# A change to a kernel

A Trainium2 kernel in raw Bass. Each change is traced through the code before it is run; then its result is given, and at the end why.

## The inputs

From the reference program:

~~~python
D_MODEL = 1024
BATCH = 1
SEQ = 256
DEPTH = 1
GRID_W = 64
CTX_LEN = 256
N_MIXERS = 2
M_HEADS = 4
M_DV = D_MODEL // M_HEADS
M_DK = M_DV // 2
M_CHUNK = 128
M_PROJ = 2 * M_HEADS * M_DK + 2 * M_HEADS * M_DV + 4 * M_HEADS
F_GROUPS = 8
F_GROUP_DIM = D_MODEL // F_GROUPS
FFN_DIM = 2816
CONV_W = 3
EPS = 1e-6
PLE_DIM = 256
MIX_WIDTH = D_MODEL
GDN_WIDTH = D_MODEL // 2
GDN_HEAD_DIM = 128
GDN_HEADS = GDN_WIDTH // GDN_HEAD_DIM
FOX_WIDTH = MIX_WIDTH - GDN_WIDTH
FOX_HEAD_DIM = 64
FOX_HEADS = FOX_WIDTH // FOX_HEAD_DIM
CONV_WIDTH = 4
CHUNK = 64
Q_BLOCK = 128
D_FF = -(-8 * D_MODEL // (3 * 256)) * 256
IN_SIZES = [3 * GDN_WIDTH, GDN_WIDTH, GDN_HEADS, GDN_HEADS, 3 * FOX_WIDTH, FOX_HEADS]
D_IN = sum(IN_SIZES)
IN_SPLITS = [sum(IN_SIZES[:i + 1]) for i in range(len(IN_SIZES) - 1)]
_drawn_inputs = setup_inputs
def setup_inputs(seed=0):
    out = dict(first_inputs(seed))
    for name, value in second_inputs(seed + 1).items():
        if name != "x":
            out[name + "_2"] = value
    return out
def setup_inputs(seed=0):
    import zlib
    import numpy as np
    out = dict(_drawn_inputs(seed))
    spreads = {}
    factors = {'ffn_conv_b': 6.832, 'ple_norm_w_2': 4.374}
    for name, (base, spread) in spreads.items():
        noise = np.random.default_rng([zlib.crc32(name.encode()), seed]).standard_normal(out[name].shape)
        drawn = base * np.exp(spread * noise) if base else spread * noise
        out[name] = __import__('jax').numpy.asarray(drawn.astype(out[name].dtype))
    for name, factor in factors.items():
        out[name] = (out[name] * factor).astype(out[name].dtype)
    return out
~~~

## The kernel

This version passes the check below. Parts that the changes do not touch are left out, as marked.

~~~python
from contextlib import ExitStack
import concourse.bass as bass
from concourse import mybir
F32 = mybir.dt.float32
F32R = mybir.dt.float32r
ALU = mybir.AluOpType
ACT = mybir.ActivationFunctionType
AX_X = mybir.AxisListType.X
P = 128
T = 256
TT = T // P
D = 1024
KD = D // P
ADA_BANKS = (0, 1, 4, 4)
MOD_COL = 256
CTX_BANKS = (2, 3, 5, 6)
CTX_ORDER = (2, 3, 0, 1)
NB = 512
EPS = 1e-6
RING = 3
GROUP = 2048
MH, DK, DV = 4, 128, 256
FF = 2816
KF = FF // P
PAIRS = KF // 2
ROUND = 3
ROUNDS = PAIRS // ROUND
GRID_W = 64
# ... lines 29 to 31 left out
FH, FD = 8, 64
# ... lines 33 to 39 stand in the diff
def plan_groups(I):
    groups, split, at = [], [], {}
    def add(w, k0, nk, c0, ncol, consumer="split"):
        if consumer == "split":
            split.append(len(groups))
        groups.append((w[k0 * P:(k0 + nk) * P, c0:c0 + ncol].rearrange("(k p) n -> p k n", p=P), nk, ncol, consumer))
    def block(name, w, c0, nk=KD, ada_after=()):
# ... lines 47 to 58 left out
        for _ in range(count):
# ... lines 60 to 79 left out
        tiles("up", I["ffn_up_w"][0], FF + 2 * j * P)
        tiles("up", I["ffn_up_w"][0], 2 * j * P)
# ... lines 82 to 84 left out
        tiles("gdn", w_in, 2 * j * P)
# ... lines 86 to 95 left out
    for j in range(PAIRS):
        tiles("gate_up", I["w_gate_up_2"][0], 2 * j * P)
# ... lines 98 to 105 stand in the diff
def two_blocks(nc, I, out):
    groups, split, at = plan_groups(I)
# ... lines 108 to 110 left out
    with ExitStack() as ctx:
        sems = {}
        def S(name):
            if name not in sems:
                sems[name] = ctx.enter_context(nc.semaphore(name))
            return sems[name]
        FAMILY = {
            "ss": (("norm1", 4), ("head", 8), ("post1", 8), ("post2", 8), ("gdn", 8), ("norm4", 4), ("norm5", 4),
# ... lines 119 to 125 stand in the diff
        for kind in ("conv_mid", "conv_done", "silu_ready", "act_hi_ready", "act_lo"):
# ... lines 127 to 130 left out
        SS = {"norm1": 0, "head": 4, "post1": 12, "norm2": 16, "post2": 20, "norm3": 24, "l2": 28, "gdn": 44,
              "norm4": 52, "norm5": 56, "final": 60}
        def base(kind, name):
            before = 0
            for stage, n in FAMILY[kind]:
                if stage == name:
                    return before
                before += n
        def sb(scope, name, shape, dt=F32):
            return scope.enter_context(nc.sbuf_tensor(name, shape, dt))
        ps = ctx.enter_context(nc.psum_tensor("ps", [P, 8, NB], F32))
        raw = sb(ctx, "raw", [P, RING, GROUP])
        w_hi = sb(ctx, "w_hi", [P, RING, GROUP], F32R)
        w_lo = sb(ctx, "w_lo", [P, RING, GROUP], F32R)
        x = sb(ctx, "x", [P, TT, D])
        full = sb(ctx, "full", [P, KD, T])
        yg = full[:].rearrange("p k t -> p (k t)").rearrange("p (t n) -> p t n", t=TT)
        h_hi = sb(ctx, "h_hi", [P, KD, T], F32R)
        h_lo = sb(ctx, "h_lo", [P, KD, T], F32R)
# ... lines 150 to 155 left out
        diag = sb(ctx, "diag", [P, 2 * TT, P])
# ... lines 157 to 160 left out
        for name, src in VEC:
# ... lines 162 to 165 left out
        cols_row = sb(ctx, "cols", [P, n_col + 2])
        cols, row_of = cols_row[:, 0:n_col], cols_row[:, n_col:n_col + 2]
        def pcol(name, k):
            return cols[:, bass.ds(col[name] + k, 1)]
        c_rows = sb(ctx, "c_rows", [2 * KD, P])
        cpad = sb(ctx, "cpad", [P, KD, 32])
        mod = sb(ctx, "mod", [P, 2 * KD, 2])
        mod2 = sb(ctx, "mod2", [P, 2 * KD])
        mhalf = sb(ctx, "mhalf", [P, 16])
        ss = sb(ctx, "ss", [P, 64])
        rstd = sb(ctx, "rstd", [P, 64])
        wg_parts = sb(ctx, "wg_parts", [P, KD, 32], F32R)
        gate_rows = sb(ctx, "gate_rows", [32, 2 * T])
        fold = sb(ctx, "fold", [32, 16])
        junk = sb(ctx, "junk", [P, D])
        mw = sb(ctx, "mw", [64, 2, 2, T], F32R)
        with ExitStack() as b1:
            gp = sb(b1, "gp", [P, 2, D])
            gp1, gp2 = gp[:, 0], gp[:, 1]
# ... lines 185 to 187 left out
            with ExitStack() as mx:
# ... lines 189 to 222 left out
                k_ctx = sb(mx, "k_ctx", [P, TT, NB])
                mod_sums, mod_rows = k_ctx[:, 0, :], k_ctx[0:2 * KD, 1, 0:P]
                bias = sb(mx, "bias", [P, 2, NB])
                wg = sb(mx, "wg", [P, KD, 16])
                gate = sb(mx, "gate", [P, 2 * TT, 16])
                gate_v = gate[:].rearrange("p t (d x h) -> p (t d) x h", d=2, x=2)
                lf = sb(mx, "lf", [P, 2 * TT * 2, MH])
                sp1 = sb(mx, "sp1", [P, 2 * TT * 2, MH])
                b_col = sb(mx, "b_col", [P, TT * 2, MH])
                u_col = sb(mx, "u_col", [P, TT * 2, MH])
                gs_col = sb(mx, "gs_col", [P, TT * 2, MH])
                ws_col = sb(mx, "ws_col", [P, TT * 2, MH])
                emt = sb(mx, "emt", [P, TT * 2, MH])
                sel = sb(mx, "sel", [64, MH, P], F32R)
                sel_f = r4[0:64, 0:MH * P].rearrange("p (h n) -> p h n", h=MH)
            with ExitStack() as fs:
                act_hi = sb(fs, "act_hi", [P, KF, T], F32R)
# ... lines 240 to 245 stand in the diff
            inv = r5f[:, 0:1024].rearrange("p (a i) -> p a i", i=P)
# ... lines 247 to 268 left out
            r6 = sb(b2, "r6", [P, 4, 3 * P])
# ... lines 270 to 285 left out
        with ExitStack() as b3:
            act2_hi = sb(b3, "act2_hi", [P, KF, T], F32R)
# ... lines 288 to 297 stand in the diff
        raw_in = [S(f"raw_in{i}") for i in range(RING)]
        hi_ready, lo_ready, group_used = S("hi_ready"), S("lo_ready"), S("group_used")
        ada1_used, ada2_used = S("ada1_used"), S("ada2_used")
        ada1_in = [S(f"ada1_in{i}") for i in range(len(ada_home))]
        def raw_view(g):
            _, nk, ncol, _ = groups[g]
            return raw[:, g % RING, :nk * ncol].rearrange("p (k n) -> p k n", k=nk)
        def part_view(part, s):
            _, nk, ncol, _ = groups[split[s]]
# ... lines 307 to 312 stand in the diff
            with eng.Fori(0, ROUNDS) as r:
# ... lines 314 to 319 left out
            def link(ins):
                count[0] += 1
                ins.then_inc(S(name), 1)
                eng.wait_ge(S(name), count[0])
# ... lines 324 to 326 left out
        def _(sp):
            sp.dma_start(c_rows[0:KD, :], I["c"][0].rearrange("(k p) -> k p", p=P)).then_inc(S("c_in"), 16)
            def load(g):
                if g >= RING:
                    old = g - RING
                    consumer = groups[old][3]
                    if consumer == "ada2":
                        sp.wait_ge(ada2_used, ada2.index(old) + 1)
                    else:
                        sp.wait_ge(lo_ready, split.index(old) + 1)
                sp.dma_start(raw_view(g), groups[g][0]).then_inc(raw_in[g % RING], 16)
# ... lines 338 to 393 left out
                pool.tensor_tensor(rstd[:, c0:c0 + n], s, mhalf[:, 0:n], ALU.pow).then_inc(S("rstd"), 1)
# ... lines 395 to 460 left out
            def post_norm(post, norm):
                for t in range(TT):
                    pool.wait_ge(S("ss"), base("ss", post) + 3 * (t + 1))
                    rms_scale(post, SS[post] + t, 1, halves=True)
                    pool.wait_ge(S("ss"), base("ss", post) + 3 * (t + 1) + 2)
                    rms_scale(norm, SS[norm] + t, 1, halves=True)
# ... lines 467 to 522 left out
        def _(act):
            s_next = [0]
            def hi_until(n):
                while s_next[0] < min(n, n_split):
                    s = s_next[0]
                    raw_arrived(act, split[s])
                    if s >= RING:
                        act.wait_ge(group_used, s - RING + 1)
                    act.copy(part_view(w_hi, s), raw_view(split[s])).then_inc(hi_ready, 1)
                    s_next[0] += 1
# ... lines 533 to 537 left out
            def load(dst, src, sem_name):
                act.dma_start(dst, src).then_inc(S(sem_name), 16)
            n_sums = [0]
            def sum_sq(src, c, width=D):
                n_sums[0] += 1
                act.activation(junk[:, 0:src.shape[-1]], src, ACT.Square, scale=width ** -0.5, accum_out=ss[:, c:c + 1]).then_inc(S("ss"), 1)
                act.wait_ge(S("ss"), n_sums[0])
# ... lines 545 to 560 stand in the diff
                hi_until(done + 2)
            def hi_T(name, banks, scale, shift=None, pairs=range(KD // 2)):
                for i in pairs:
                    act.wait_ge(S("tr"), base("tr", name) + i + 1)
                    for k in (2 * i, 2 * i + 1):
                        src = ps[:, banks[i], k % 2 * T:(k % 2 + 1) * T]
                        if shift is None:
                            ins = act.activation(h_hi[:, k, :], src, ACT.Copy, scale=scale(k))
                        else:
                            ins = act.activation(h_hi[:, k, :], src, ACT.Identity, scale=scale(k), bias=shift(k))
                        ins.then_inc(S("hi"), 1)
# ... lines 572 to 708 left out
            for h in range(MH):
                head_squares(h)
                if h == 1:
                    act.wait_ge(S("ada_sum"), 2)
                    act.copy(mod_sums, ps[:, 2, :]).then_inc(S("mods_out"), 1)
                    act.wait_ge(S("mods_out"), 3)
                    for j in range(4):
                        load(mod_rows[4 * j:4 * j + 4, :], mod_sums[32 * j:32 * j + 1, :].rearrange("o (k p) -> o k p", p=P), "small_in")
# ... lines 717 to 724 stand in the diff
                j = ROUND * r + u
                act.wait_ge(group_used, U0 + 2 * j + 1)
# ... lines 727 to 733 stand in the diff
                act.activation(cv[:, u], cv[:, u], ACT.Silu).then_inc(S("silu_ready"), 1)
                hi_ahead(U0 + 4, r, u)
                act.wait_ge(S("act_full"), ROUND + j + 1)
# ... lines 737 to 743 stand in the diff
            load(wsm[:, :, 8:16], I["w_in_2"][0][:, f0:f0 + FH].rearrange("(k p) n -> p k n", p=P), "small_in")
            load(gprm[:, 0:4], I["dt_bias_2"][0].partition_broadcast(P), "small_in")
# ... lines 746 to 751 stand in the diff
            act.copy(wg_parts[:, :, 0:16], wsm[:]).then_inc(S("wg_hi"), 1)
            def gdn_mid(j, ahead=True):
                s = at["gdn"][j]
# ... lines 755 to 761 stand in the diff
            def gdn_silu(j):
                for f in (2 * j, 2 * j + 1):
                    act.wait_ge(S("conv2_done"), f + 1)
                    act.activation(r5[:, f, :], r5[:, f, :], ACT.Silu).then_inc(S("conv2_silu"), 1)
# ... lines 766 to 773 left out
            def fsum_out(i):
                act.wait_ge(S("fsum_mm"), i + 1)
                act.activation(neg_c[:, 2 * i:2 * i + 2, :], ps[:, 7, :].rearrange("p (b t) -> p b t", b=2), ACT.Copy,
                               scale=-1.0).then_inc(S("neg_c_out"), 1)
# ... lines 778 to 789 left out
            def bank_out(dst, bank, want, func=None):
                if func is None:
                    act.copy(dst, ps[:, bank, :]).then_inc(S(want), 1)
                else:
                    act.activation(dst, ps[:, bank, :], func).then_inc(S(want), 1)
# ... lines 795 to 806 left out
            hi_until(at["gdn"][2] + 4)
            gdn_silu(2)
            gdn_mid(3)
            gdn_silu(3)
            token_squares(0)
            token_squares(1)
            fsum_out(1)
# ... lines 814 to 827 left out
            def v_out(t):
                g0 = at["fox_v"][0]
# ... lines 830 to 911 left out
            hi_until(at["att_out"][0] + 5)
# ... lines 913 to 919 stand in the diff
            hi_until(V0 + 3)
            def gate_up_step(r, u):
                j = ROUND * r + u
                act.wait_ge(group_used, V0 + 2 * j + 1)
                act.wait_ge(S("act_full"), base("act_full", "gate_up") + j + 1)
# ... lines 925 to 928 left out
                act.wait_ge(S("act_full"), base("act_full", "gate_up") + ROUND + j + 1)
# ... lines 930 to 946 stand in the diff
                for t in range(TT):
                    i = TT * n + t
                    if t == 1:
                        act.wait_ge(group_used, done + 2 * n)
                    elif n == 0:
                        act.wait_ge(S("ple_mm"), 1)
# ... lines 953 to 968 left out
        def _(dve):
# ... lines 970 to 990 left out
            def lo_until(n):
                while s_next[0] < min(n, n_split):
                    s = s_next[0]
                    while a_next[0] < len(ada2) and ada2[a_next[0]] < split[s]:
                        ada2_group()
                    dve.wait_ge(hi_ready, s + 1)
                    dve.tensor_tensor(part_view(w_lo, s), raw_view(split[s]), part_view(w_hi, s).bitcast(F32),
                                      ALU.subtract).then_inc(lo_ready, 1)
                    s_next[0] += 1
# ... lines 1000 to 1004 left out
            def lo_part(lo, src, hi, want):
                dve.tensor_tensor(lo, src, hi.bitcast(F32), ALU.subtract).then_inc(S(want), 1)
            def transposed(name, banks, scale, shift=None, pairs=range(KD // 2)):
                for k in range(2 * pairs.start, 2 * pairs.stop):
# ... lines 1009 to 1015 left out
                    ins.then_inc(S("hT"), 1)
            def diagonal(name, t, count):
# ... lines 1018 to 1030 stand in the diff
                    for n in range(2):
                        c = slice(n * NB, (n + 1) * NB)
                        r = SS[post] + t
# ... lines 1034 to 1046 stand in the diff
            def first_diagonals(c):
                dve.wait_ge(S("rstd"), c + 1)
                for t in (TT * c, TT * c + 1):
                    dve.tensor_scalar(diag[:, t, :], ident[:], rstd[:, t:t + 1], None, ALU.mult).then_inc(S("diag"), 1)
# ... lines 1051 to 1224 left out
                    dve.tensor_tensor(gain[:, c], gain[:, c], ps[:, bank + n, :], ALU.mult).then_inc(S("mods_out"), 1)
# ... lines 1226 to 1255 left out
            link(dve.tensor_tensor(mod2[:], ps[:, 7, 0:2 * KD], bias2, ALU.add))
# ... lines 1257 to 1267 stand in the diff
                j = ROUND * r + u
                for f in range(2):
# ... lines 1270 to 1276 stand in the diff
                    dve.scalar_tensor_tensor(rows[:, :, :-1], src[:, :, 1:], pcol("conv_w", 2 * KF + k), rows[:, :, :-1],
                                             ALU.mult, ALU.add).then_inc(S("conv_done"), 1)
# ... lines 1279 to 1285 stand in the diff
                lo_part(act_lo[:, pair, :], actf[:, u], act_hi[:, pair, :], "act_lo")
            rounds(dve, up_step)
            s_next[0] = U0 + 2 * PAIRS + 3
            lo_until(at["down"][1] + 2)
# ... lines 1290 to 1296 stand in the diff
                lo_until(at["gdn"][j] + 3)
# ... lines 1298 to 1304 stand in the diff
                            link(ins)
# ... lines 1306 to 1363 left out
            def bank(b):
                return heads(ps[:, b, :])
# ... lines 1366 to 1473 left out
                    dve.tensor_tensor(x[:, t, c], x[:, t, c], ps[:, OUT_BANKS[n][t], :], ALU.add).then_inc(S("x_upd"), 1)
            for t in range(TT):
                diagonal("norm4", t, base("rstd", "norm4") + t + 1)
            dve.sem_inc(S("act_full"), ROUND)
# ... lines 1478 to 1480 left out
            def gate_up_step(r, u):
                j = ROUND * r + u
# ... lines 1483 to 1506 stand in the diff
                    c = slice(n * NB, (n + 1) * NB)
                    dve.wait_ge(S("sig_ready"), i + 1)
                    link(dve.tensor_tensor(pgate[:, t, c], pgate[:, t, c], sig[:, i % 2, :], ALU.mult))
                    dve.tensor_tensor(x[:, t, c], x[:, t, c], pgate[:, t, c], ALU.add).then_inc(S("x_upd"), 1)
                    dve.wait_ge(S("x_upd"), 16 + i + 1)
                    dve.tensor_tensor(pgate[:, t, c], x[:, t, c], gp3[:, c], ALU.mult).then_inc(S("gained"), 1)
# ... lines 1513 to 1519 left out
        def _(pe):
            def mm3(dst, left, right, first, last):
                (l_hi, l_lo), (r_hi, r_lo) = left, right
                pe.matmul(dst, l_hi, r_hi, start=first, stop=False)
                pe.matmul(dst, l_hi, r_lo, start=False, stop=False)
                return pe.matmul(dst, l_lo, r_hi, start=False, stop=last)
            def weights(s):
                pe.wait_ge(lo_ready, s + 1)
                return part_view(w_hi, s), part_view(w_lo, s)
            def token_group(s, g0, nk, source, ready=None):
                a_hi, a_lo, t, bank = source
                hi, lo = part_view(w_hi, s), part_view(w_lo, s)
                tok = slice(t * P, (t + 1) * P)
                k0 = 4 * (s - g0)
                for i, k in enumerate(range(k0, min(k0 + 4, nk))):
                    if ready is not None:
                        ready(k, t)
# ... lines 1537 to 1573 stand in the diff
                    if after_first is not None and s == g0:
                        after_first()
                if tail:
                    for i, source in enumerate(sources):
                        for s in (last - 1, last):
                            weights(s)
# ... lines 1580 to 1585 stand in the diff
                s, r = in_round(s, r)
                pe.wait_ge(lo_ready, s + 1 + 2 * ROUND * r)
                hi, lo = part_view(w_hi, s), part_view(w_lo, s)
                if ready is not None:
# ... lines 1590 to 1604 left out
                    ins.then_inc(group_used, 1)
                    return
                for f in range(2):
# ... lines 1608 to 1610 left out
                    for k in range(KD):
# ... lines 1612 to 1619 stand in the diff
                        ins = pe.matmul(dst, x[:, t, k * P:(k + 1) * P], diag[:, t, :], start=True, stop=True)
                        if t == TT - 1 and k % 2:
                            ins.then_inc(S("tr"), 1)
            def hT(name):
                return lambda k, t: pe.wait_ge(S("hT"), base("hT", name) + k + 1) if t == 0 else None
            def flip(dst, src):
                n = src.shape[0]
                return pe.transpose(dst, src, ident[0:n, 0:n])
            X0, X1 = (h_hi, h_lo, 0), (h_hi, h_lo, 1)
# ... lines 1629 to 1632 left out
            def ada1_group(i):
                r, half, home = i // 2, i % 2, i % len(ada_home)
# ... lines 1635 to 1876 left out
# ... lines 1877 to 1909 stand in the diff
# ... lines 1910 to 2157 left out
            for t in range(TT):
# ... lines 2159 to 2186 stand in the diff
        'w_in_2', 'conv_w_2', 'a_log_2', 'dt_bias_2', 'gdn_norm_w_2', 'fox_f_bias_2', 'w_out_2', 'ffn_norm_w_2',
# ... lines 2188 to 2203 left out
~~~

## The check

Each version is built for the chip and then run in the instruction-level simulator with its race detector on. The run must end, and the outputs must be finite and agree with the reference within bounds. A version can fail by a data race, a semaphore race, a deadlock, NaN or inf, wrong values, a read of memory that it has not written, or a refusal by the build. The simulator fills memory that was never written with NaN and refuses most reads of bytes that still belong to an earlier tile. The race detector takes semaphore waits and drains, with what follows from them, as order. Queue order serves between TensorE's matmuls and transposes, except in the row-tile case below; on another engine it does not order a compute instruction's write after an earlier compute instruction's read, whatever the distance. It also counts as data races, when nothing orders them, two engines on one PSUM bank and 32-partition quadrant, reads included; two matmuls from different row tiles of one tiling mode into one bank and quadrant; and two Pool instructions in which different Q7 cores both read or both write the same 16 partitions, the cores being counted from each operand's start partition. A wait on an engine's compute instruction covers its earlier compute instructions. Most reads of SBUF or PSUM bytes last written under another tensor's name are refused, padding included.

## Change 1, to the kernel above

~~~diff
--- before.py
+++ after.py
@@ -33,7 +33,7 @@
 PLE = 256
 LEVELS = (2, 4, 8, 16, 32, 64)
 FOX_STEPS = ((1, None), (2, None), (3, 4), (5, 6), (7, 8), (9, None))
-NORM_BANKS = {"norm2": (6, 7, 2, 3), "norm3": (2, 3, 4, 5), "norm4": (4, 5, 6, 7), "norm5": (4, 5, 6, 7)}
+NORM_BANKS = {"norm2": (6, 7, 2, 3), "norm3": (2, 3, 4, 5), "norm4": (4, 5, 6, 7),}
 TOKEN_BANKS = (4, 5, 6, 3)
 MIX_PAIRS = (2, 3, 0, 1)
 NEG = -1.0e30
@@ -98,8 +98,6 @@
         tiles("gate_up", I["w_gate_up_2"][0], FF + 2 * j * P)
     for n in range(2):
         block("down2", I["w_down_2"][0], n * NB, KF)
-    at["ple_p"] = [len(split)]
-    add(I["w_ple_proj_2"][0], 0, 2, 0, D)
     for n in range(2):
         block("ple_g", I["w_ple_gate_2"][0], n * NB)
     return groups, split, at
@@ -119,7 +117,7 @@
                    ("final", 4)),
             "rstd": (("norm1", 2), ("head", 4), ("post1", 4), ("post2", 4), ("gdn", 2), ("norm4", 2), ("norm5", 2),
                      ("final", 2)),
-            "t0_done": (("mix_out", 1), ("down", 1), ("att_out", 1), ("ple_g", 1)),
+            "t0_done": (("mix_out", 1), ("down", 1), ("att_out", 1), ("down2", 1), ("ple_g", 1)),
             "diag": (("norm1", 4), ("norm2", 2), ("norm3", 2), ("norm4", 2), ("norm5", 2)),
         }
         FAMILY["act_full"] = (("up", ROUND + PAIRS), ("gate_up", ROUND + PAIRS))
@@ -240,6 +238,13 @@
                 act_lo = sb(fs, "act_lo", [P, KF, T], F32R)
                 cv = sb(fs, "cv", [P, ROUND, 2, T])
                 actf = sb(fs, "actf", [P, ROUND, 2, T])
+                p_tok = cv[:, 0]
+                pw_raw = actf[:, 0:2].rearrange("p r f t -> p (r f t)").rearrange("p (k n) -> p k n", k=2)
+                pw_hi = sb(fs, "pw_hi", [P, 2, NB], F32R)
+                pw_lo = sb(fs, "pw_lo", [P, 2, NB], F32R)
+                p_hi = sb(fs, "p_hi", [P, 2, T], F32R)
+                p_lo = sb(fs, "p_lo", [P, 2, T], F32R)
+                p_out = sb(fs, "p_out", [P, TT, NB])
         with ExitStack() as b2:
             r5 = sb(b2, "r5", [P, 12, T])
             r5f = r5[:].rearrange("p f t -> p (f t)")
@@ -288,10 +293,6 @@
             act2_lo = sb(b3, "act2_lo", [P, KF, T], F32R)
             sil = sb(b3, "sil", [P, ROUND, 2, T])
             actf2 = sb(b3, "actf2", [P, ROUND, 2, T])
-            p_tok = sb(b3, "p_tok", [P, TT, PLE])
-            pT = sb(b3, "pT", [P, 2, T])
-            p_hi = sb(b3, "p_hi", [P, 2, T], F32R)
-            p_lo = sb(b3, "p_lo", [P, 2, T], F32R)
             gp3 = sb(b3, "gp3", [P, D])
             sig = sil[:].rearrange("p r f t -> p (r f t)")[:, 0:2 * NB].rearrange("p (a n) -> p a n", a=2)
             pgate = sb(b3, "pgate", [P, TT, D])
@@ -307,6 +308,14 @@
             return part[:, s % RING, :nk * ncol].rearrange("p (k n) -> p k n", k=nk)
         def raw_arrived(eng, g, r=0):
             eng.wait_ge(raw_in[g % RING], 16 * (g // RING + 1) + 16 * (2 * ROUND // RING) * r)
+        def up_bank(u):
+            return (2 * u + 4) % 6
+        def gdn_bank(j):
+            return j % 2 if j else 6
+        def tile_bank(t, k):
+            return ps[:, 4 + 2 * t + k // 4, k % 4 * P:(k % 4 + 1) * P]
+        def p_rows(n):
+            return out[0, :, n * NB:(n + 1) * NB].rearrange("(t p) n -> p t n", p=P)
         def in_round(s, r):
             return (s + 2 * ROUND * r, 0) if isinstance(r, int) else (s, r)
         def rounds(eng, step):
@@ -545,16 +554,33 @@
             def norm_half(name, updates, i, t, n):
                 act.wait_ge(S("x_upd"), updates + i + 1)
                 sum_sq(x[:, t, n * NB:(n + 1) * NB], SS[name] + TT * n + t)
-            def post_norm(post, norm, product, bank0, updates):
+            def p_weights_hi(n):
+                act.wait_ge(S("last_in"), 48 + 16 * n)
+                if n:
+                    act.wait_ge(S("p_mm"), n)
+                act.copy(pw_hi[:], pw_raw).then_inc(S("pw_step"), 1)
+            def p_weights_in(n):
+                load(pw_raw, I["w_ple_proj_2"][0][:, n * NB:(n + 1) * NB].rearrange("(k p) n -> p k n", p=P), "last_in")
+            def p_store(n):
+                act.wait_ge(S("p_mm"), n + 1)
+                if n:
+                    act.wait_ge(S("p_stored"), 16 * n)
+                for t in range(TT):
+                    act.copy(p_out[:, t, :], ps[:, t, :]).then_inc(S("p_out"), 1)
+                act.wait_ge(S("p_out"), TT * (n + 1))
+                act.dma_start(p_rows(n), p_out[:]).then_inc(S("p_stored"), 16)
+            def post_norm(post, norm, product, banks, updates, middle):
                 for n in range(2):
                     done = at[product][n] + at[product][1] - at[product][0]
                     hi_until(done + 2 - n)
+                    if n:
+                        middle()
                     for t in range(TT):
                         if n == 1 and t == 0:
                             act.wait_ge(S("t0_done"), base("t0_done", product) + 1)
                         else:
                             act.wait_ge(group_used, done)
-                        sum_sq(ps[:, bank0 + 2 * n + t, :], SS[post] + TT * n + t)
+                        sum_sq(ps[:, banks[n] + t, :], SS[post] + TT * n + t)
                         if n == 1:
                             for half in range(2):
                                 norm_half(norm, updates, 2 * t + half, t, half)
@@ -717,8 +743,15 @@
                 if h:
                     hi_T("y1", (0, 1, 0, 1), lambda k: pcol("m_norm", k), pairs=range(h - 1, h))
             hi_T("y1", (0, 1, 0, 1), lambda k: pcol("m_norm", k), pairs=range(MH - 1, MH))
-            post_norm("post1", "norm2", "mix_out", 2, 0)
+            load(p_tok, I["p_2"][0, 0].rearrange("(t p) n -> p t n", p=P), "last_in")
+            p_weights_in(0)
+            def p_parts():
+                act.wait_ge(S("p_step"), 1)
+                act.copy(p_hi[:], ps[:, 0, :].rearrange("p (k t) -> p k t", k=2)).then_inc(S("p_step"), 1)
+                p_weights_hi(0)
+            post_norm("post1", "norm2", "mix_out", (2, 4), 0, p_parts)
             hi_T("norm2", NORM_BANKS["norm2"], scale=lambda k: mod2[:, KD + k:KD + k + 1], shift=lambda k: mod2[:, k:k + 1])
+            p_store(0)
             U0 = at["up"][0]
             hi_until(U0 + 3)
             def up_step(r, u):
@@ -727,7 +760,7 @@
                 act.wait_ge(S("act_full"), j + 1)
                 for f in range(2):
                     k = 2 * j + f
-                    act.activation(cv[:, u, f, :], ps[:, 2 * u, f * T:(f + 1) * T], ACT.Identity,
+                    act.activation(cv[:, u, f, :], ps[:, up_bank(u), f * T:(f + 1) * T], ACT.Identity,
                                    bias=pcol("conv_b", k), scale=pcol("conv_w", KF + k)).then_inc(S("conv_mid"), 1)
                 hi_ahead(U0 + 3, r, u)
                 act.wait_ge(S("conv_done"), 2 * j + 2)
@@ -737,7 +770,9 @@
                 act.copy(act_hi[:, bass.ds(2 * j, 2), :], actf[:, u]).then_inc(S("act_hi_ready"), 1)
             rounds(act, up_step)
             s_next[0] = U0 + 2 * PAIRS + 3
-            post_norm("post2", "norm3", "down", 4, 4)
+            act.wait_ge(S("act_lo"), PAIRS)
+            p_weights_in(1)
+            post_norm("post2", "norm3", "down", (2, 6), 4, lambda: p_weights_hi(1))
             load(wsm[:, :, 0:8], I["w_in_2"][0][:, 4 * GH * GD:4 * GH * GD + 2 * GH].rearrange("(k p) n -> p k n", p=P),
                  "small_in")
             f0 = 4 * GH * GD + 2 * GH + 3 * FH * FD
@@ -746,6 +781,7 @@
             load(gprm[:, 4:8], I["a_log_2"][0].partition_broadcast(P), "small_in")
             load(gprm[:, 8:16], I["fox_f_bias_2"][0].partition_broadcast(P), "small_in")
             hi_T("norm3", NORM_BANKS["norm3"], lambda k: pcol("attn_norm", k))
+            p_store(1)
             G0 = at["gdn"][0]
             hi_until(G0 + 3)
             act.wait_ge(S("small_in"), 16 * 11)
@@ -755,7 +791,7 @@
                 hi_until(s + 3)
                 act.wait_ge(group_used, s + 1)
                 for f in range(2):
-                    act.activation(r5[:, 2 * j + f, :], ps[:, j % 2, f * T:(f + 1) * T], ACT.Copy,
+                    act.activation(r5[:, 2 * j + f, :], ps[:, gdn_bank(j), f * T:(f + 1) * T], ACT.Copy,
                                    scale=pcol("conv2", 36 + 2 * j + f)).then_inc(S("conv2_mid"), 1)
                 if ahead:
                     hi_until(s + 4)
@@ -913,7 +949,8 @@
             for i in range(4):
                 norm_half("norm4", 8, i, i // 2, i % 2)
             hi_until(at["att_out"][0] + 6)
-            load(p_tok[:], I["p_2"][0, 0].rearrange("(t p) n -> p t n", p=P), "last_in")
+            for n in range(2):
+                load(pgate[:, :, n * NB:(n + 1) * NB], p_rows(n), "last_in")
             load(gp3[:], I["final_norm_w_2"].partition_broadcast(P), "last_in")
             hi_T("norm4", NORM_BANKS["norm4"], lambda k: pcol("ffn_norm", k))
             V0 = at["gate_up"][0]
@@ -930,17 +967,20 @@
                 act.copy(act2_hi[:, bass.ds(2 * j, 2), :], actf2[:, u]).then_inc(S("act_hi_ready"), 1)
             rounds(act, gate_up_step)
             s_next[0] = V0 + 2 * PAIRS + 3
-            act.wait_ge(S("p_step"), 2)
-            act.copy(p_hi[:], pT[:]).then_inc(S("p_step"), 1)
-            hi_until(at["down2"][1] + 6 + 2)
-            for i in range(4):
-                norm_half("norm5", 12, i, i % 2, i // 2)
-            hi_until(at["ple_p"][0] + 3)
-            act.wait_ge(group_used, at["ple_p"][0] + 1)
-            for n in range(2):
-                for t in range(TT):
-                    bank_out(pgate[:, t, n * NB:(n + 1) * NB], 2 * n + t, "p_out")
-            hi_T("norm5", NORM_BANKS["norm5"], lambda k: pcol("ple_norm", k))
+            def tile_hi(t):
+                for k in range(KD):
+                    act.wait_ge(S("tr"), base("tr", "norm5") + 2 * t + k // 4 + 1)
+                    act.activation(h_hi[:, k, t * P:(t + 1) * P], tile_bank(t, k), ACT.Copy, scale=pcol("ple_norm", k))\
+                        .then_inc(S("hi"), 1)
+            hi_until(at["ple_g"][0] + 1)
+            for t in range(TT):
+                norm_half("norm5", 12, t, t, 0)
+            norm_half("norm5", 12, 2, 0, 1)
+            hi_until(at["ple_g"][0] + 2)
+            tile_hi(0)
+            norm_half("norm5", 12, 3, 1, 1)
+            hi_until(at["ple_g"][0] + 3)
+            tile_hi(1)
             hi_until(n_split)
             done = at["ple_g"][0] + 2
             for n in range(2):
@@ -1018,13 +1058,17 @@
                 dve.wait_ge(S("rstd"), count)
                 c = SS[name] + t
                 dve.tensor_scalar(diag[:, t, :], ident[:], rstd[:, c:c + 1], None, ALU.mult).then_inc(S("diag"), 1)
-            def post_norm(post, norm, gain, bank0):
+            def p_weights_lo(n):
+                dve.wait_ge(S("pw_step"), 2 * n + 1)
+                lo_part(pw_lo[:], pw_raw, pw_hi[:], "pw_step")
+            def post_norm(post, norm, gain, banks, middle):
                 def gained(n, t, count):
                     dve.wait_ge(S("ss"), base("ss", post) + count)
                     c = slice(n * NB, (n + 1) * NB)
-                    link(dve.tensor_tensor(yg[:, t, c], ps[:, bank0 + 2 * n + t, :], gain[:, c], ALU.mult))
+                    link(dve.tensor_tensor(yg[:, t, c], ps[:, banks[n] + t, :], gain[:, c], ALU.mult))
                 gained(0, 0, 1)
                 gained(0, 1, 2)
+                middle()
                 for t in range(TT):
                     gained(1, t, 3 * (t + 1))
                     dve.wait_ge(S("rstd"), base("rstd", post) + 2 * t + 1)
@@ -1034,13 +1078,6 @@
                         dve.scalar_tensor_tensor(x[:, t, c], yg[:, t, c], rstd[:, r:r + 1], x[:, t, c], ALU.mult, ALU.add)\
                             .then_inc(S("x_upd"), 1)
                     diagonal(norm, t, base("rstd", post) + 2 * t + 2)
-            def residual(name, nk):
-                for n in range(2):
-                    lo_until(at[name][n] + nk + 2)
-                    dve.wait_ge(group_used, at[name][n] + nk)
-                    c = slice(n * NB, (n + 1) * NB)
-                    for t in range(TT):
-                        dve.tensor_tensor(x[:, t, c], x[:, t, c], ps[:, 4 + 2 * n + t, :], ALU.add).then_inc(S("x_upd"), 1)
             def ada1_rows(n):
                 dve.wait_ge(ada1_used, 2 * n + 2)
                 dve.tensor_copy(ada_rows[:, n, :], ps[:, ADA_BANKS[n], :]).then_inc(S("ada_rows"), 1)
@@ -1257,11 +1294,15 @@
             link(dve.scalar_tensor_tensor(mod2[:, KD:], mod2[:, KD:], 1.0, cols[:, col["pre_ffn"]:col["pre_ffn"] + KD],
                                           ALU.add, ALU.mult))
             lo_until(at["mix_out"][1] + 3)
-            post_norm("post1", "norm2", gp1, 2)
+            def p_parts():
+                dve.wait_ge(S("p_step"), 2)
+                lo_part(p_lo[:], ps[:, 0, :].rearrange("p (k t) -> p k t", k=2), p_hi[:], "p_step")
+                p_weights_lo(0)
+            post_norm("post1", "norm2", gp1, (2, 4), p_parts)
             dve.sem_inc(S("act_full"), ROUND)
             transposed("norm2", NORM_BANKS["norm2"], lambda k: mod2[:, KD + k:KD + k + 1], lambda k: mod2[:, k:k + 1])
-            def up_half(u):
-                return ps[:, 2 * u + 1, :].rearrange("p (f t) -> p f t", f=2)
+            def half_of(bank):
+                return ps[:, bank, :].rearrange("p (f t) -> p f t", f=2)
             U0 = at["up"][0]
             lo_until(U0 + 3)
             def up_step(r, u):
@@ -1270,7 +1311,7 @@
                     k = 2 * j + f
                     dve.wait_ge(S("conv_mid"), 2 * j + 2)
                     rows = cv[:, u, f, :].rearrange("p (r w) -> p r w", w=GRID_W)
-                    src = ps[:, 2 * u, f * T:(f + 1) * T].rearrange("p (r w) -> p r w", w=GRID_W)
+                    src = ps[:, up_bank(u), f * T:(f + 1) * T].rearrange("p (r w) -> p r w", w=GRID_W)
                     dve.scalar_tensor_tensor(rows[:, :, 1:], src[:, :, :-1], pcol("conv_w", k), rows[:, :, 1:],
                                              ALU.mult, ALU.add).then_inc(S("conv_left"), 1)
                     dve.wait_ge(S("conv_left"), k + 1)
@@ -1279,7 +1320,7 @@
                 lo_ahead(U0 + 3, r, u)
                 dve.wait_ge(S("silu_ready"), j + 1)
                 dve.wait_ge(group_used, U0 + 2 * j + 2)
-                dve.tensor_tensor(actf[:, u], cv[:, u], up_half(u), ALU.mult).then_inc(S("act_full"), 1)
+                dve.tensor_tensor(actf[:, u], cv[:, u], half_of(up_bank(u) + 1), ALU.mult).then_inc(S("act_full"), 1)
                 lo_ahead(U0 + 4, r, u)
                 dve.wait_ge(S("act_hi_ready"), j + 1)
                 pair = bass.ds(2 * j, 2)
@@ -1290,7 +1331,7 @@
             dve.wait_ge(S("ada_sum"), 4)
             times_gate(0, gp2)
             lo_until(at["down"][1] + 6 + 1)
-            post_norm("post2", "norm3", gp2, 4)
+            post_norm("post2", "norm3", gp2, (2, 6), lambda: p_weights_lo(1))
             transposed("norm3", NORM_BANKS["norm3"], lambda k: pcol("attn_norm", k))
             G0 = at["gdn"][0]
             def gdn(j):
@@ -1298,7 +1339,7 @@
                 dve.wait_ge(S("conv2_mid"), 2 * j + 2)
                 for f in (2 * j, 2 * j + 1):
                     for back in (1, 2, 3):
-                        src = ps[:, j % 2, (f % 2) * T:(f % 2) * T + T - back]
+                        src = ps[:, gdn_bank(j), (f % 2) * T:(f % 2) * T + T - back]
                         ins = dve.scalar_tensor_tensor(r5[:, f, back:], src, pcol("conv2", 12 * (3 - back) + f),
                                                        r5[:, f, back:], ALU.mult, ALU.add)
                         if back < 3:
@@ -1483,24 +1524,39 @@
                 lo_ahead(V0 + 3, r, u)
                 dve.wait_ge(S("silu_ready"), PAIRS + j + 1)
                 dve.wait_ge(group_used, V0 + 2 * j + 2)
-                dve.tensor_tensor(actf2[:, u], sil[:, u], up_half(u), ALU.mult).then_inc(S("act_full"), 1)
+                dve.tensor_tensor(actf2[:, u], sil[:, u], half_of(2 * u + 1), ALU.mult).then_inc(S("act_full"), 1)
                 lo_ahead(V0 + 4, r, u)
                 dve.wait_ge(S("act_hi_ready"), PAIRS + j + 1)
                 pair = bass.ds(2 * j, 2)
                 lo_part(act2_lo[:, pair, :], actf2[:, u], act2_hi[:, pair, :], "act_lo")
             rounds(dve, gate_up_step)
             s_next[0] = V0 + 2 * PAIRS + 3
-            dve.wait_ge(S("p_step"), 1)
-            dve.tensor_copy(pT[:].rearrange("p k t -> p (k t)"), ps[:, 6, :]).then_inc(S("p_step"), 1)
-            dve.wait_ge(S("p_step"), 3)
-            lo_part(p_lo[:], pT[:], p_hi[:], "p_step")
-            residual("down2", 6)
-            for t in range(TT):
-                diagonal("norm5", t, base("rstd", "norm5") + t + 1)
-            transposed("norm5", NORM_BANKS["norm5"], lambda k: pcol("ple_norm", k))
+            def residual(n, t):
+                c = slice(n * NB, (n + 1) * NB)
+                dve.tensor_tensor(x[:, t, c], x[:, t, c], ps[:, 4 + 2 * n + t, :], ALU.add).then_inc(S("x_upd"), 1)
+            def tile_lo(t):
+                for k in range(KD):
+                    tok = slice(t * P, (t + 1) * P)
+                    dve.wait_ge(S("hi"), base("hi", "norm5") + t * KD + k + 1)
+                    dve.scalar_tensor_tensor(h_lo[:, k, tok], tile_bank(t, k), pcol("ple_norm", k),
+                                             h_hi[:, k, tok].bitcast(F32), ALU.mult, ALU.subtract).then_inc(S("hT"), 1)
+            lo_until(at["down2"][1] + 2)
+            dve.wait_ge(group_used, at["down2"][0] + 6)
+            residual(0, 0)
+            residual(0, 1)
+            lo_until(at["ple_g"][0] + 1)
+            dve.wait_ge(S("t0_done"), base("t0_done", "down2") + 1)
+            residual(1, 0)
+            diagonal("norm5", 0, base("rstd", "norm5") + 1)
+            lo_until(at["ple_g"][0] + 2)
+            dve.wait_ge(group_used, at["down2"][1] + 6)
+            residual(1, 1)
+            tile_lo(0)
+            diagonal("norm5", 1, base("rstd", "norm5") + 2)
+            lo_until(at["ple_g"][0] + 3)
+            tile_lo(1)
             lo_until(n_split)
-            dve.wait_ge(S("p_out"), 4)
-            dve.wait_ge(S("last_in"), 48)
+            dve.wait_ge(S("last_in"), 16 * 7)
             for n in range(2):
                 for t in range(TT):
                     i = TT * n + t
@@ -1537,37 +1593,28 @@
                     ins = mm3(ps[:, bank, :], (a_hi[:, k, tok], a_lo[:, k, tok]), (hi[:, i, :], lo[:, i, :]),
                               k == 0, k == nk - 1)
                 return ins
-            def high_parts(s, g0, sources, name):
-                hi, lo = part_view(w_hi, s), part_view(w_lo, s)
-                for i, (a_hi, _, t, bank) in enumerate(sources):
-                    for j in range(4):
-                        k = 4 * (s - g0) + j
-                        if i == 0:
-                            pe.wait_ge(S("hi"), base("hi", name) + k + 1)
-                        tok = slice(t * P, (t + 1) * P)
-                        pe.matmul(ps[:, bank, :], a_hi[:, k, tok], hi[:, j, :], start=k == 0, stop=False)
-                        pe.matmul(ps[:, bank, :], a_hi[:, k, tok], lo[:, j, :], start=False, stop=False)
-            def low_parts(s, g0, source, name):
-                _, a_lo, t, bank = source
-                hi = part_view(w_hi, s)
+            def normed_tile(s, t, bank):
+                hi, lo = weights(s)
+                tok, g0 = slice(t * P, (t + 1) * P), at["ple_g"][0]
                 for j in range(4):
                     k = 4 * (s - g0) + j
-                    pe.wait_ge(S("hT"), base("hT", name) + k + 1)
-                    ins = pe.matmul(ps[:, bank, :], a_lo[:, k, t * P:(t + 1) * P], hi[:, j, :], start=False, stop=k == KD - 1)
+                    pe.wait_ge(S("hi"), base("hi", "norm5") + t * KD + k + 1)
+                    pe.matmul(ps[:, bank, :], h_hi[:, k, tok], hi[:, j, :], start=k == 0, stop=False)
+                    pe.matmul(ps[:, bank, :], h_hi[:, k, tok], lo[:, j, :], start=False, stop=False)
+                for j in range(4):
+                    k = 4 * (s - g0) + j
+                    pe.wait_ge(S("hT"), base("hT", "norm5") + t * KD + k + 1)
+                    ins = pe.matmul(ps[:, bank, :], h_lo[:, k, tok], hi[:, j, :], start=False, stop=k == KD - 1)
                 return ins
-            def token_block(g0, sources, nk=KD, after_first=None, ready=None, free=None, done=None, tail=None,
-                            split_of=None):
+            def token_block(g0, sources, nk=KD, after_first=None, ready=None, free=None, done=None, tail=None, middle=None):
                 last = g0 + (nk + 3) // 4 - 1
                 together = range(g0, last - 1 if tail else last + 1)
                 for s in together:
                     weights(s)
-                    if split_of is not None:
-                        high_parts(s, g0, sources, split_of)
                     for i, source in enumerate(sources):
                         if free is not None and s == g0:
                             free(i)
-                        ins = (low_parts(s, g0, source, split_of) if split_of is not None else
-                               token_group(s, g0, nk, source, ready))
+                        ins = token_group(s, g0, nk, source, ready)
                         if done is not None and s == last and i < len(sources) - 1:
                             ins.then_inc(S(done), 1)
                     ins.then_inc(group_used, 1)
@@ -1580,6 +1627,8 @@
                             ins = token_group(s, g0, nk, source, ready)
                             if i == len(sources) - 1:
                                 ins.then_inc(group_used, 1)
+                                if s < last and middle is not None:
+                                    middle()
                             elif s == last:
                                 ins.then_inc(S("t0_done"), 1)
             def feature_tiles(s, bank, r=0, ready=None, between=None):
@@ -1612,8 +1661,28 @@
                         ins = mm3(ps[:, bank, f * T:(f + 1) * T], (hi[:, k, fs_], lo[:, k, fs_]),
                                   (h_hi[:, k, :], h_lo[:, k, :]), k == 0, k == KD - 1)
                 ins.then_inc(group_used, 1)
-            def transposed(name):
-                for t in range(TT):
+            def tile_turned(t):
+                pe.wait_ge(S("diag"), base("diag", "norm5") + t + 1)
+                for k in range(KD):
+                    ins = pe.matmul(tile_bank(t, k), x[:, t, k * P:(k + 1) * P], diag[:, t, :], start=True, stop=True)
+                    if k % 4 == 3:
+                        ins.then_inc(S("tr"), 1)
+            def p_product(n):
+                pe.wait_ge(S("p_step"), 3)
+                pe.wait_ge(S("pw_step"), 2 * (n + 1))
+                if n:
+                    pe.wait_ge(S("p_out"), TT)
+                    pe.wait_ge(S("mods_out"), 5)
+                for t in range(TT):
+                    for k in range(2):
+                        tok = slice(t * P, (t + 1) * P)
+                        ins = mm3(ps[:, t, :], (p_hi[:, k, tok], p_lo[:, k, tok]), (pw_hi[:, k, :], pw_lo[:, k, :]),
+                                  k == 0, k == 1)
+                ins.then_inc(S("p_mm"), 1)
+            def transposed(name, between=None):
+                for t in range(TT):
+                    if t and between is not None:
+                        between()
                     pe.wait_ge(S("diag"), base("diag", name) + t + 1)
                     for k in range(KD):
                         dst = ps[:, NORM_BANKS[name][k // 2], k % 2 * T + t * P:k % 2 * T + (t + 1) * P]
@@ -1877,33 +1946,40 @@
             pe.wait_ge(S("h_sum"), 2 * MH)
             pe.wait_ge(S("small_in"), 16 * 6)
             flip(ps[:, 7, 0:2 * KD], mod_rows).then_inc(S("ada_sum"), 1)
+            pe.wait_ge(S("last_in"), 48)
+            for k in range(2):
+                for t in range(TT):
+                    ins = flip(ps[:, 0, k * T + t * P:k * T + (t + 1) * P], p_tok[:, t, k * P:(k + 1) * P])
+            ins.then_inc(S("p_step"), 1)
             token_block(at["mix_out"][1], [(*X0, 4), (*X1, 5)], tail="t0_done")
-            def ffn(name, norm):
+            def ffn(name, norm, bank):
                 def step(r, u):
                     pe.wait_ge(S("act_full"), base("act_full", name) + ROUND * r + u + 1)
+                    if name == "up" and u == 1:
+                        pe.wait_ge(S("p_out"), TT)
                     for half in range(2):
-                        feature_tiles(at[name][2 * u + half], 2 * u + half, r, norm if u == half == 0 else None)
+                        feature_tiles(at[name][2 * u + half], bank(u) + half, r, norm if u == half == 0 else None)
                 rounds(pe, step)
-            def second(name, first, hi, lo, before_last=None, gate=None):
+            def second(name, first, hi, lo, banks, gate=None, middle=None):
                 pe.wait_ge(S("act_full"), base("act_full", first) + PAIRS + ROUND - 2)
                 for n in range(2):
-                    token_block(at[name][n], [(hi, lo, 0, 4 + 2 * n), (hi, lo, 1, 5 + 2 * n)], nk=KF,
+                    token_block(at[name][n], [(hi, lo, 0, banks[n]), (hi, lo, 1, banks[n] + 1)], nk=KF,
                                 ready=lambda k, t: pe.wait_ge(S("act_lo"), base("act_lo", first) + k // 2 + 1) if not n and not t else None,
-                                tail="t0_done" if n and name == "down" else None, after_first=gate if n else None)
-                    if n == 0 and before_last is not None:
-                        before_last()
+                                tail="t0_done" if n else None, after_first=gate if n else None, middle=middle)
             def gate2():
                 pe.wait_ge(ada2_used, len(ada2))
                 pe.wait_ge(S("act_full"), ROUND + PAIRS)
                 gate_vector(3, 0)
-            transposed("norm2")
-            ffn("up", "norm2")
-            second("down", "up", act_hi, act_lo, gate=gate2)
-            transposed("norm3")
+            transposed("norm2", lambda: p_product(0))
+            ffn("up", "norm2", up_bank)
+            second("down", "up", act_hi, act_lo, (2, 6), gate=gate2)
+            transposed("norm3", lambda: p_product(1))
             def gdn_tiles(j, between=None):
                 if j >= 2:
                     pe.wait_ge(S("conv2_done"), 2 * (j - 1))
-                feature_tiles(at["gdn"][j], j % 2, ready="norm3" if j == 0 else None, between=between)
+                elif j == 1:
+                    pe.wait_ge(S("p_out"), 2 * TT)
+                feature_tiles(at["gdn"][j], gdn_bank(j), ready="norm3" if j == 0 else None, between=between)
             def to_tokens(i, t, bank):
                 pe.wait_ge(S("conv2_silu"), 4 * i + 4)
                 for h in range(GH):
@@ -2159,28 +2235,18 @@
                 att_out(2, t)
                 att_out(3, t)
             transposed("norm4")
-            ffn("gate_up", "norm4")
-            pe.wait_ge(S("last_in"), 48)
-            for k in range(2):
-                for t in range(TT):
-                    ins = flip(ps[:, 6, k * T + t * P:k * T + (t + 1) * P], p_tok[:, t, k * P:(k + 1) * P])
-            ins.then_inc(S("p_step"), 1)
-            second("down2", "gate_up", act2_hi, act2_lo, lambda: pe.wait_ge(S("p_step"), 2))
+            ffn("gate_up", "norm4", lambda u: 2 * u)
+            second("down2", "gate_up", act2_hi, act2_lo, (4, 6), middle=lambda: tile_turned(0))
             pe.wait_ge(S("act_full"), 2 * (ROUND + PAIRS))
-            pe.wait_ge(S("p_step"), 4)
-            s = at["ple_p"][0]
-            hi, lo = weights(s)
-            for n in range(2):
-                for t in range(TT):
-                    for k in range(2):
-                        tok, c = slice(t * P, (t + 1) * P), slice(n * NB, (n + 1) * NB)
-                        ins = mm3(ps[:, 2 * n + t, :], (p_hi[:, k, tok], p_lo[:, k, tok]), (hi[:, k, c], lo[:, k, c]),
-                                  k == 0, k == 1)
-            ins.then_inc(group_used, 1)
-            pe.wait_ge(S("x_upd"), 16)
-            transposed("norm5")
-            pe.wait_ge(S("p_out"), 4)
-            token_block(at["ple_g"][0], [(*X0, 0), (*X1, 1)], split_of="norm5", done="ple_mm")
+            for t in range(TT):
+                if t:
+                    tile_turned(t)
+                for s in (at["ple_g"][0], at["ple_g"][0] + 1):
+                    ins = normed_tile(s, t, t)
+                    if t == 1:
+                        ins.then_inc(group_used, 1)
+                if t == 0:
+                    ins.then_inc(S("ple_mm"), 1)
             token_block(at["ple_g"][1], [(*X0, 2), (*X1, 3)], tail="t0_done")
 _INS = ['x', 'c', 'ctx', 'c_ctx', 'ada_w', 'ada_b', 'pre_mix_g', 'post_mix_g', 'pre_ffn_g', 'post_ffn_g', 'ffn_up_w',
         'ffn_conv_w', 'ffn_conv_b', 'ffn_down_w', 'm_in_w', 'm_in_b', 'm_norm_g', 'm_out_w', 'p_2', 'attn_norm_w_2',
~~~

### Trace

1. The diff, in order.
- `NORM_BANKS`: the norm5 entry goes. `plan_groups`: the `ple_p` weight group goes. `t0_done` gains a `down2` stage.
- Scope `fs`: `p_tok` and `pw_raw` become views of `cv` and `actf`; new `pw_hi`, `pw_lo`, `p_hi`, `p_lo`, `p_out`. Scope `b3` loses `p_tok`, `pT`, `p_hi`, `p_lo`.
- Helpers: `up_bank`, `gdn_bank`, `tile_bank`, and `p_rows`, a view of DRAM `out`.
- ScalarE: `p_weights_hi`, `p_weights_in`, `p_store`; `post_norm` with a bank tuple and `middle`; p loads before post1; up banks; second p load before post2; `pgate` loaded from `p_rows`; norm5 by token tile.
- VectorE: `p_weights_lo`, `p_parts`, new banks, `residual`, `tile_lo`, final wait `16 * 7`.
- TensorE: `normed_tile`, `middle` in `token_block`, `tile_turned`, `p_product`, `between` in `transposed`, p_tok flips into bank 0, new down banks, ple_g by tile.

2. Does the removed plan entry leave stale uses? `at["ple_p"]` occurred in `hi_until(at["ple_p"][0] + 3)`, in ScalarE's `group_used` wait and in TensorE's block. All three go. The removed `ple_p` group had one `group_used` increment, and that goes with its plan entry. down2 still gives six increments per n, and ple_g n=0 gives two through `if t == 1`. The counts agree.

3. PSUM banks. `up_bank(u)` for u = 0, 1, 2 gives 4, 0, 2, with the up halves in 5, 1, 3. Down writes (2,3) then (6,7). Norm2 turns into 6, 7, 2, 3 while mix_out sums sit in 2, 3, 4, 5. p_product writes banks 0 and 1 between the two token tiles. Is bank 0 still holding the flipped `p_tok` when p_product(0) overwrites it? TensorE waits `p_step >= 3`; ScalarE's copy from bank 0 brings 2 and VectorE's `lo_part` from bank 0 brings 3, so both readers are finished. Up with u=1 writes bank 0 and waits `p_out >= TT`, which is 2, after both copies out of banks 0 and 1. That closes.

4. p_product(1) in norm3: banks 0, 1 against norm3 banks 2 to 5. It waits `p_out >= 2`, `mods_out >= 5` and `pw_step >= 4`. `gdn_bank` gives 6, 1, 0, 1; j=0 uses bank 6, and j=1 waits `p_out >= 4` before bank 1. j=2 waits for conv2 progress and comes later in TensorE order than that wait, so bank 0 is covered also.

5. `pw_raw`, 2·512·4 = 4096 bytes, fits in `actf[:, 0:2]`. The second load waits `act_lo >= PAIRS`, after the last reads of `actf` by VectorE; ScalarE's own copies raised `act_hi_ready`, which VectorE waited on before that. Is `pw_hi` overwritten too soon at n=1? ScalarE waits `p_mm >= 1`, after TensorE read both parts; VectorE's subtract is behind `pw_step` 2, which TensorE waited on. Covered.

6. `last_in` counts. Before the first p_weights_hi wait of 48 the printed loads are p_tok and pw0, 32. The passing code waits 48 with printed loads p_tok and gp3, also 32, so one further load stands in a left-out line. The new total, p_tok, pw0, pw1, two pgate, gp3 and that one, is 7·16 = 112, equal to `16 * 7`. The place of the unseen load is not printed; 48 is met if it comes early, and no verdict rests on it.

7. Now the DRAM round trip. `p_store(n)` ends with `act.dma_start(p_rows(n), p_out[:]).then_inc(S("p_stored"), 16)`. For n=0: no wait, the copies raise `p_out` to 2, the store raises `p_stored` to 16 when it lands. For n=1: `act.wait_ge(S("p_stored"), 16 * n)` waits 16, so `p_out` may be refilled; the copies reach 4, the second store raises `p_stored` to 32.
Who waits for 32? The name `p_stored` is new, so unchanged lines cannot carry a wait on it. In the added lines it stands only in p_store: the wait at 16 and the increment. Nothing waits for 32.

8. The reader of those bytes: `load(pgate[:, :, n * NB:(n + 1) * NB], p_rows(n), "last_in")`, with `load` a bare `act.dma_start`. For n=0 the wait at 16 in p_store(1) puts the first store before it. For n=1 it reads `out` columns 512 to 1023, which the second store writes. Does the common ScalarE queue order the two? The Trainium skill, under DMA bandwidth and descriptors, says that a DMA reading what an earlier DMA wrote may see stale data even on the same engine and queue, and that the issuing engine must wait on the first one's completion semaphore. Could another wait bring it in? A wait on a later ScalarE compute instruction shows that the DMA was issued, not that it landed; the `last_in` and `small_in` increments awaited before the reload belong to DMAs issued before the second store. Distance in time is long, with gdn and attention in between, so real data would probably be right, yet no order exists.

9. The same missing wait on the SBUF side. `p_out` lies in scope `fs` after act_hi 22528, act_lo 22528, cv 6144, actf 6144, pw 8192 and p parts 4096: offset 69632 to 73728. Scope `b2` then reuses the space, and its full extent is not printed. In `b3`, act2 45056, sil and actf2 12288, gp3 4096 and pgate 8192 end at 69632, just below `p_out`, if the scope starts at the same base and nothing else precedes. So the SBUF overlap is not shown, and the DRAM pair stands alone.

10. Norm5 by tile. `tile_bank(0, k)` uses banks 4, 5 and `tile_bank(1, k)` banks 6, 7. `tile_turned(0)` runs as `middle` after t=0 of down2 n=1, whose sums are in 6 and 7. Are banks 4 and 5 free? The `diag` wait follows VectorE's residual(0, 0) and residual(0, 1), which read banks 4 and 5. `tile_turned(1)` waits diag 2, after residual(1, 0) and residual(1, 1), which read 6 and 7. ScalarE's tile_hi precedes VectorE's tile_lo through `hi`. Could this cycle block? Diagonal 0 needs the x tile 0 sums, the second of them behind tile 1's first half in ScalarE's order; residual(1, 0) needs `t0_done`, raised before `middle`. No cycle appears.

11. Ranking: the store of p half 1 into `out` and its reload into `pgate` have no semaphore between them on any schedule, so the detector would have an unordered write and read of DRAM. Other new accesses close on printed waits. The forecast is a data race on `out`, columns 512 to 1023.

Verdict before the run: it fails with a data race (chance of passing: 8 in 100).

### Result

The version failed with a data race.

~~~text
RaceCondition: Single-core race (core 0)
WRITE(r6) without proper synchronization with prior op READ(p_out) that updates p_stored to 32, but this WRITE only waited on p_stored >= 16. The prior op is SDMA packets on HWDGE queue of Activation (qActDynamicHW) engines 0,1,2,3,4,5,6,7,8,9,10,11,12,13,14,15 (#35 on engine 0).
Prior Instruction I-1328 : ACT DMACopy wait:S[p_out]>=4 out=[dt.float32@out_set+512:[[1024, 128], [131072, 2], [1, 512]]] in=[dt.float32@p_out_set:[[1024, 128], [512, 2], [1, 512]]] queue=qActDynamicHW mode=Copy oob_is_err=True cce_op=AluOpType.bypass single_packet=False ant_dge_precooked=True  update:S[p_stored]+=16
Current Instruction I-1391 : ACT Activation wait:S[tok_T]>=1 out=[dt.float32@r6_set:[[1536, 128], [1, 512]]] in=[dt.float32@ps_set+2048:[[4096, 128], [1, 512]], 0, 1, 0] func=ActivationFunctionType.Square  update:S[sq_ready]++1
~~~

## Trying a fix

Steps 7 to 9 found it: store I-1328 reads p_out and raises p_stored to 32, only 16 is awaited, and I-1391 writes r6 there. ScalarE must wait for 32 after p_store(1), covering step 8's reload. Separately, tile_lo's k + 1 wait lets VectorE share tile_hi's PSUM bank.

~~~diff
--- before.py
+++ after.py
@@ -783,4 +783,5 @@
             hi_T("norm3", NORM_BANKS["norm3"], lambda k: pcol("attn_norm", k))
             p_store(1)
+            act.wait_ge(S("p_stored"), 32)
             G0 = at["gdn"][0]
             hi_until(G0 + 3)
@@ -1538,5 +1539,5 @@
                 for k in range(KD):
                     tok = slice(t * P, (t + 1) * P)
-                    dve.wait_ge(S("hi"), base("hi", "norm5") + t * KD + k + 1)
+                    dve.wait_ge(S("hi"), base("hi", "norm5") + t * KD + k // 4 * 4 + 4)
                     dve.scalar_tensor_tensor(h_lo[:, k, tok], tile_bank(t, k), pcol("ple_norm", k),
                                              h_hi[:, k, tok].bitcast(F32), ALU.mult, ALU.subtract).then_inc(S("hT"), 1)
~~~

The wait for 32 puts the second store before ScalarE's later writes and the pgate reload; gdn work on VectorE follows through conv2_mid. The tile_lo wait now takes all four ScalarE reads of a bank, which need only tr, so no cycle forms. A left-out Pool or VectorE write over p_out that bypasses ScalarE, or a later fault not yet reached, remains the risk. Chance of passing: 85 in 100.

The patched version passed the check.

The run confirms that the two waits together pass the check; the patched version was not run on a chip. Neither hunk was run alone, so the need for the `tile_lo` wait rests on the bank rule. The cure is real. It gives up the overlap of the second store with the start of gdn; `token_squares(0)` looks a possible later place, but its body is left out. "Steps 7 to 9 found it" is too wide: step 9 denied the SBUF pair.

## Why change 1 failed

The overlap that step 9 did not find: scope `fs` is closed before scope `b2` is opened, and `b2` places `r6` on bytes that `p_out` holds, as the message shows; the offsets are not printed. The `Square` probably comes from `token_squares`, whose body is left out.

The deciding rule comes from the check and the message: a ScalarE store's read of its source is ordered before a later write by a compute engine only through a wait that shows the store complete, here one on the store's semaphore at 32. The Trainium skill's page "DMA: Bandwidth & Descriptors" says the same of the chip: only the full count shows that the data landed. Before the change no printed store left `fs`: ScalarE copied the sums into `pgate` by `bank_out`.

On a chip the write could put wrong columns into `out`, though the store probably finishes first; not run.

The second rule is in the check, and the Trainium skill's page "PSUM — Partial Sum Buffer" reports the same collision on trn2: two engines on one PSUM bank and quadrant race, reads included, unless waits order their accesses to it.

The trace in hindsight. Step 7 found the missing wait, but not the pair that the message names. Step 9's "the DRAM pair stands alone" is false: `r6` overwrites `p_out`. The offsets of `b2` sat in left-out lines, and the same base for `b3` was an assumption, since `fs` lies inside `b1`, which holds `gp`. Step 10's "ScalarE's tile_hi precedes VectorE's tile_lo through `hi`" fails as a closure: the wait of k + 1 lets VectorE read k = 0 while ScalarE reads k = 1, both in bank 4. So step 11's "Other new accesses close on printed waits" is false too. The patched version takes away this second hazard, which the failing run did not reach, and orders the DRAM pair.

To carry over. When a change adds a DMA out of a scoped buffer, look for a wait on its last completion count before the scope's bytes are reused and before its destination is read. When two engines share a PSUM bank by pieces, check that the wait covers the whole bank.
